# A change to a kernel

A Trainium2 kernel in raw Bass. Each change is traced through the code before it is run; then its result is given, and at the end why.

## The inputs

From the reference program:

~~~python
D_MODEL = 1024
BATCH = 1
SEQ = 512
DEPTH = 2
N_MIXERS = 2
MIX_WIDTH = D_MODEL
X_WIDTH = D_MODEL // 4
N_X_HEADS = 4
X_HEAD_DIM = X_WIDTH // N_X_HEADS
SEQ_MIX_WIDTH = MIX_WIDTH - X_WIDTH
LIN_HEAD_DIM = 128
N_LIN_HEADS = SEQ_MIX_WIDTH // LIN_HEAD_DIM
CONV_WIDTH = 4
CHUNK = 64
SB_HEAD_DIM = 64
N_SB_HEADS = SEQ_MIX_WIDTH // SB_HEAD_DIM
SB_BLOCK = 128
N_MEM = 256
D_FF = 4 * D_MODEL
EPS = 1e-6
N_A_LAYERS = (DEPTH + 1) // 2
N_B_LAYERS = DEPTH // 2
IN_A = 4 * SEQ_MIX_WIDTH + 2 * N_LIN_HEADS + X_WIDTH
IN_B = 3 * SEQ_MIX_WIDTH + X_WIDTH
DEPTH_2 = 1
HG_HEADS = 8
HG_DK = 128
HG_DV = D_MODEL // HG_HEADS
HG_KW = HG_HEADS * HG_DK
HG_VW = HG_HEADS * HG_DV
HG_CHUNK = 32
CONV_WIDTH_2 = D_MODEL
CONV_K = 31
IN_SIZES = (HG_KW, HG_KW, HG_VW, HG_VW, CONV_WIDTH_2, CONV_WIDTH_2, D_MODEL, D_MODEL)
IN_SPLITS = tuple(int(s) for s in np.cumsum(IN_SIZES)[:-1])
N_IN = sum(IN_SIZES)
PEER_HEADS = 8
PEER_NKEYS = 128
PEER_EXPERTS = PEER_NKEYS * PEER_NKEYS
def setup_inputs(seed=0):
    out = dict(first_inputs(seed))
    for name, value in second_inputs(seed + 1).items():
        if name != "x":
            out[name + "_2"] = value
    return out
def setup_inputs(seed=0):
    import zlib
    import numpy as np
    out = dict(_drawn_inputs(seed))
    spreads = {}
    factors = {'mem_norm': 3.521,
     'dt_bias_a': 8.0,
     'ada_b_2': 7.698,
     'norm1_g_2': 8.0,
     'lb_logits_2': 3.765,
     'hg_norm_g_2': 8.0,
     'conv_b_2': 64.0,
     'conv_ln_g_2': 64.0,
     'conv_ln_b_2': 64.0,
     'norm2_g_2': 40.023,
     'final_g_2': 7.812}
    for name, (base, spread) in spreads.items():
        noise = np.random.default_rng([zlib.crc32(name.encode()), seed]).standard_normal(out[name].shape)
        drawn = base * np.exp(spread * noise) if base else spread * noise
        out[name] = jnp.asarray(drawn.astype(out[name].dtype))
    for name, factor in factors.items():
        out[name] = (out[name] * factor).astype(out[name].dtype)
    return out
~~~

## The kernel

This version passes the check below. Parts that the changes do not touch are left out, as marked.

~~~python
from contextlib import ExitStack
import concourse.bass as bass
from concourse import mybir
F32 = mybir.dt.float32
F32R = mybir.dt.float32r
U32 = mybir.dt.uint32
ALU = mybir.AluOpType
ACT = mybir.ActivationFunctionType
AX_X = mybir.AxisListType.X
P = 128
SEQ = 512
D = 1024
DT = D // P
TT = SEQ // P
DEPTH = 2
XW = D // 4
XT = XW // P
# ... lines 18 to 21 left out
LH = MW // P
# ... lines 23 to 25 left out
NMEM = 256
# ... lines 27 to 32 left out
PH = 8
NKEY = 128
TOPK = 16
HP = 2 * PH
RING = 4
UNIT_K = 8
UNIT_N = 256
QUARTERS = 4
QT = FF // P // QUARTERS
HALVES = 4
GATHER = 16
class Tile:
    def __init__(self, sem, n, bank, use):
        self.sem, self.n, self.bank, self.use = sem, n, bank, use
class Unit:
    def __init__(self, u, src, cols):
        self.u, self.slot, self.load = u, u % RING, u // RING + 1
        self.src, self.cols = src, cols
def build(nc, a, out):
    ctx = ExitStack()
    with ctx:
        def sb(name, shape, dt=F32):
            return ctx.enter_context(nc.sbuf_tensor(name, shape, dt))
        def sem(name):
            return ctx.enter_context(nc.semaphore(name))
        ring = sb("weight_ring", [P, RING, UNIT_K * UNIT_N])
        X = sb("residual", [P, DT, SEQ])
        H = sb("normed", [P, DT, SEQ])
# ... lines 61 to 79 left out
        VT = (sum(n for _, n in VROWS) + P - 1) // P
        vec = sb("vector_columns", [P, VT * P])
        ada = sb("ada", [P, 6, DT])
        c_col = sb("silu_c", [P, DT])
# ... lines 84 to 86 left out
        memk = sb("mem_keys", [P, DEPTH, XT, NMEM])
# ... lines 88 to 91 left out
        psum = [ctx.enter_context(nc.psum_tensor(f"bank{i}", [P, 512], F32)) for i in range(8)]
        voff = {}
# ... lines 94 to 102 left out
        landed = [sem(f"weights_landed{i}") for i in range(RING)]
        half_done = sem("half_unit_done")
        psum_full = sem("psum_full")
        bank_out = [sem(f"bank_read{i}") for i in range(8)]
# ... lines 107 to 113 left out
        count = {"aux": 0, "unit": 0}
        uses = [0] * 8
        units = []
        def aux(bank):
            count["aux"] += 1
            uses[bank] += 1
            return Tile(psum_full, count["aux"], bank, uses[bank])
        def unit(src, cols=UNIT_N):
            u = Unit(len(units), src, cols)
            units.append(u)
            return u
        def half_tile(u, half, bank):
            uses[bank] += 1
            return Tile(half_done, 2 * u.u + half + 1, bank, uses[bank])
        def k_major(w):
            return w.rearrange("(k p) n -> p k n", p=P)
        def column_units(w, first, n):
            us = [unit(k_major(w)[:, :, first + UNIT_N * j:first + UNIT_N * (j + 1)]) for j in range(n)]
            return us, [half_tile(u, h, (2 * j + h) % 4) for j, u in enumerate(us) for h in range(2)]
# ... lines 133 to 135 left out
        norms = [aux(4)]
        kv_units, key_tiles, value_tiles = [], [], []
        for l in range(DEPTH):
            uk = unit(k_major(a["w_mem_kv"][l])[:, :, 0:XW])
            uv = unit(k_major(a["w_mem_kv"][l])[:, :, XW:2 * XW])
            kv_units.append((uk, uv))
# ... lines 142 to 149 stand in the diff
                c["turn"].append([aux(6), aux(7)])
                if x + 1 < XH:
                    c["sc"].append([aux(4), aux(5)])
# ... lines 153 to 169 left out
                    m["units"], m["up_tiles"], m["down_tiles"] = uu + du, ut, dt
# ... lines 171 to 180 left out
        memq_tiles = [[half_tile(uses_q, h, 2 + h) for h in range(2)]]
        l2_sums = [aux(4 + i % 4) for i in range(2 * LH)]
        tok_turn = aux(6)
        cross = [plan_cross()]
# ... lines 185 to 191 stand in the diff
                for j in range(GH):
                    if lv:
                        if lv < LEVELS - 1:
                            tx.append(aux(2 * j))
# ... lines 196 to 201 stand in the diff
                d["vturn"].append(aux(2 * j + 1))
            for j in range(GH):
# ... lines 204 to 224 left out
        mlps = [plan_mlp(0)]
# ... lines 226 to 273 left out
        hg[HH - 1]["kv"], hg[HH - 1]["o"] = aux(6), aux(7)
        zga_units, zga_tiles = column_units(w2, Z_GA, D // UNIT_N)
# ... lines 276 to 286 stand in the diff
            row_sums.append([aux(i) for i in range(2)])
            peer_back.append([aux(2 + i) for i in range(2)])
            if n + 2 < TT:
                peer_scores.append([aux(4 + i) for i in range(HP // 4)])
        norms.append(aux(4))
# ... lines 292 to 348 left out
        merged_f = hk_f
        mod_gain = sb("modulated_gain", [P, 2, DT])
        pq_f = region(0, HP)
        key_rows = arena[:, F2:F2 + HP * P].rearrange("p (i d) -> p i d", d=P)
        rows = arena[:, HP * SEQ:HP * SEQ + GATHER * D].rearrange("p (s d) -> p s d", d=D)
        keys_t, score_s, work_a, work_b = [ring[:, i, :] for i in range(4)]
        h_tok = Y[:, :, :].rearrange("p a n -> p (a n)").rearrange("p (t d) -> p t d", d=D)
        y_acc = H[:, :, :].rearrange("p a n -> p (a n)").rearrange("p (t d) -> p t d", d=D)
        tk = sqb[:, :, :].rearrange("p a n -> p (a n)")
        top_v = tk[:, 0:HP * TOPK].rearrange("p (i k) -> p i k", k=TOPK)
        top_i = tk[:, HP * TOPK:2 * HP * TOPK].bitcast(U32).rearrange("p (i k) -> p i k", k=TOPK)
        top_f = tk[:, 2 * HP * TOPK:3 * HP * TOPK].rearrange("p (i k) -> p i k", k=TOPK)
        NE = PH * TOPK
        best = tk[:, 3 * HP * TOPK:3 * HP * TOPK + NE].rearrange("p (h k) -> p h k", k=TOPK)
# ... lines 363 to 365 left out
        e_first, e_second = rs[:, 2 * NE:3 * NE], rs[:, 3 * NE:4 * NE]
        gates = [rs[:, (4 + i) * NE:(5 + i) * NE] for i in range(2)]
        experts = [rs[:, (6 + i) * NE:(7 + i) * NE].bitcast(U32) for i in range(2)]
        expert_w = sb("expert_weight", [P, NE])
# ... lines 370 to 376 stand in the diff
        gate_pass = sb("gate_pass", [P, 1])
        gate_sum = sb("gate_sum", [P, 2, PH])
# ... lines 379 to 411 left out
        ada_ready = sem("ada_ready")
# ... lines 413 to 431 left out
        id_ready = sem("expert_ids_ready")
        soft_in = sem("gate_logits_ready")
        soft_out = sem("gate_exp_ready")
        row_landed = [sem(f"row_landed{i}") for i in range(GATHER)]
        ids_copied = sem("row_ids_copied")
        pass_done = sem("slots_passed")
        row_free = sem("row_free")
        odd_free = sem("odd_row_free")
        diag_ready = sem("diagonals_ready")
        dots_taken = sem("dots_kept")
# ... lines 442 to 448 left out
        def full(eng, t):
            eng.wait_ge(t.sem, t.n)
        def have(eng, t):
            eng.wait_ge(bank_out[t.bank], t.use)
        def free(pe, t):
            if t.use > 1:
                pe.wait_ge(bank_out[t.bank], t.use - 1)
        pre_mlp = [2, 4]
        class Chain:
            def __init__(self, eng, s):
                self.eng, self.s, self.n = eng, s, 0
# ... lines 460 to 463 left out
            def link(self, ins):
                self.eng.wait_ge(self.s, self.mark(ins))
            def wait(self, n):
                self.eng.wait_ge(self.s, n)
# ... lines 468 to 475 left out
        def blk(ap, n):
            return ap[:, n * P:(n + 1) * P]
# ... lines 478 to 484 left out
        for name, _ in VROWS:
# ... lines 486 to 496 left out
        @block.sync
        def _(sp):
            sp.dma_start(x_rows, a["x"].rearrange("o (t p) d -> p (o t) d", p=P)).then_inc(s_x, 16)
            sp.dma_start(mem_rows, a["mem"].rearrange("o (t p) d -> p (o t) d", p=P)).then_inc(s_mem, 16)
            def load(u):
                if u.u >= RING:
                    sp.wait_ge(half_done, 2 * (u.u - RING + 1))
                sp.dma_start(ring[:, u.slot, 0:u.src.shape[1] * u.cols].rearrange("p (k n) -> p k n", n=u.cols),
                             u.src).then_inc(landed[u.slot], 16)
            def load_mlp(l):
                up, down = k_major(a["w_up"][l]), k_major(a["w_down"][l])
                with sp.Fori(0, QUARTERS) as i:
                    for j, u in enumerate(mlps[l]["units"]):
                        src = (up[:, :, bass.ds(i * (4 * UNIT_N) + j * UNIT_N, UNIT_N)] if j < 4 else
                               down[:, bass.ds(i * QT, QT), (j - 4) * UNIT_N:(j - 3) * UNIT_N])
                        sp.wait_ge(half_done, i * 16 + 2 * (u.u - RING + 1))
                        sp.dma_start(ring[:, u.slot, :].rearrange("p (k n) -> p k n", n=UNIT_N),
                                     src).then_inc(landed[u.slot], 16)
            for u in units[:mlps[0]["first"]]:
                load(u)
            load_mlp(0)
# ... lines 518 to 528 stand in the diff
                sp.dma_start(out[0, n * P:(n + 1) * P, :], h_tok[:, n, :]).then_inc(stored, 16)
            sp.wait_ge(stored, 16 * TT)
        @block.gpsimd
        def _(pool):
# ... lines 533 to 553 left out
            for g, d in enumerate(delta):
                for lv in range(LEVELS):
                    for j in range(GH):
                        if lv == 0:
                            have(pool, d["prep"][j][3])
                        else:
                            full(pool, d["X"][lv - 1][j])
                            if lv == 1:
                                pool.wait_ge(unit_ready, g * GH + j + 1)
# ... lines 563 to 580 left out
            for h in range(HH):
                for lv in range(LEVELS):
                    half = 1 << lv
# ... lines 584 to 590 left out
                    pool.tensor_tensor(dif[:, :, half:], b[:, :, half:], mid, ALU.subtract).then_inc(h_sub, 1)
# ... lines 592 to 596 left out
            phase = 0
            for n in range(TT):
                for table in (a["peer_u_2"][0], a["peer_v_2"][0]):
                    if phase % 2 == 0 and n:
                        pool.wait_ge(odd_free, PH + n * NE // 2)
                    with pool.Fori(0, PH // 2) as i:
                        pool.wait_ge(pass_done, i * 9 + (phase * 36 + 1))
                        pool.wait_ge(id_ready, i + (n * (PH // 2) + 1))
                        pool.tensor_tensor(gate_pass[:], zeros[:, 0:1], zeros[:, 0:1], ALU.add).then_inc(pass_done, 1)
# ... lines 606 to 624 left out
        def _(pe):
            nrm = [0]
            def norm_sum(t, width=SEQ, sq=None):
                i = nrm[0]
                nrm[0] += 1
                free(pe, t)
                for k in range(DT):
                    pe.wait_ge(sq_ready, DT * i + k + 1)
                    m = pe.matmul(psum[t.bank][:, 0:width], ones[:], sq[:, k, :] if sq is not None else
                                  sqb[:, k % 2, 0:width], start=k == 0, stop=k == DT - 1)
                    if k < DT - 1:
                        m.then_inc(sq_used, 1)
                    else:
                        m.then_inc(psum_full, 1)
            def block_of(u, k, c, n=P):
                return ring[:, u.slot, k * u.cols + c:k * u.cols + c + n]
            def project(us, tiles, rhs, width=SEQ, ready=None):
                for j, u in enumerate(us):
                    pe.wait_ge(landed[u.slot], 16 * u.load)
                    for h in range(2):
                        t = tiles[2 * j + h]
                        free(pe, t)
                        for k in range(DT):
                            if ready and j == 0 and h == 0:
                                ready(k)
                            m = pe.matmul(psum[t.bank][:, 0:width], block_of(u, k, h * P), rhs[:, k, :],
                                          start=k == 0, stop=k == DT - 1)
                        m.then_inc(half_done, 1)
            pre = [0]
            def normed(k):
                pe.wait_ge(norm_out, DT * pre[0] + k + 1)
            def turn(t, parts):
                free(pe, t)
                at = 0
                for src in parts:
                    r, c = src.shape
                    m = pe.transpose(psum[t.bank][0:c, at:at + r], src, ident[0:r, 0:r])
                    at += r
                m.then_inc(psum_full, 1)
            def cross_attention(l):
                c = cross[l]
                q, kk, vv = memq_of[l], memk[:, l], memv[:, l]
                def scores(x):
                    r = slice((x % 2) * XD, (x % 2) * XD + XD)
                    for b in range(2):
# ... lines 670 to 675 left out
                        m.then_inc(psum_full, 1)
# ... lines 677 to 679 left out
                for x in range(XH):
# ... lines 681 to 692 left out
                    m.then_inc(psum_full, 1)
            def head_sums(tiles, base):
                for i, t in enumerate(tiles):
                    free(pe, t)
                    pe.wait_ge(hs_ready, base + i + 1)
                    pe.matmul(psum[t.bank][:], ones[:], sqb[:, i % 2, :], start=True, stop=True).then_inc(psum_full, 1)
            def split_product(u, h, w, t, a_hi, a_lo, ready):
# ... lines 700 to 705 left out
                m.then_inc(half_done, 1)
            def mlp(l):
                m = mlps[l]
                with pe.Fori(0, QUARTERS) as i:
                    for j, u in enumerate(m["units"]):
                        up = j < 4
                        a_hi, a_lo = (in_hi, in_lo) if up else (hid_hi, hid_lo)
                        for h in range(2):
# ... lines 714 to 716 left out
                            def ready(k):
# ... lines 718 to 736 left out
            for l in range(DEPTH):
                uk, uv = kv_units[l]
                project([uk], key_tiles[l], mem_n, NMEM, normed if l == 0 else None)
                pe.wait_ge(landed[uv.slot], 16 * uv.load)
                for n in range(2):
                    t = value_tiles[l][n]
                    free(pe, t)
                    for k in range(DT):
                        m = pe.matmul(psum[t.bank][:, 0:XW], mem_n[:, k, n * P:(n + 1) * P], block_of(uv, k, 0, XW),
# ... lines 746 to 760 stand in the diff
            pe.wait_ge(landed[head_unit.slot], 16 * head_unit.load)
            for h, t in enumerate(head_tiles):
                free(pe, t)
# ... lines 764 to 766 left out
                m.then_inc(half_done, 1)
# ... lines 768 to 773 left out
            for g, d in enumerate(delta):
                heads = range(g * GH, (g + 1) * GH)
                for j, h in enumerate(heads):
                    gb, kk, qk, bb = d["prep"][j]
                    free(pe, gb)
                    pe.matmul(psum[gb.bank][:], ident[0:LH, h:h + 1].to_broadcast([LH, P]), gc6, start=True,
                              stop=True).then_inc(psum_full, 1)
                    if j == 0 and g == 0:
                        pe.wait_ge(hn_out, 2 * LH)
                    for t, rhs in ((kk, k_f), (qk, q_f)):
                        free(pe, t)
                        for n in range(TT):
                            m = pe.matmul(blk(psum[t.bank], n), blk(k_f[:, h, :], n), blk(rhs[:, h, :], n), start=True,
                                          stop=True)
                        m.then_inc(psum_full, 1)
# ... lines 789 to 794 stand in the diff
                        free(pe, t)
                        pe.wait_ge(lvl_ready, (g * LEVELS + lv) * GH + j + 1)
                        for n in range(TT):
# ... lines 798 to 803 stand in the diff
                        t = d["UX"][lv][j]
                        if lv == 1:
                            pe.wait_ge(unit_ready, g * GH + j + 1)
                        free(pe, t)
                        have(pe, d["X"][lv][j])
                        if lv < LEVELS - 1:
# ... lines 810 to 812 left out
                            m.then_inc(psum_full, 1)
                        for n in range(TT):
                            m = pe.matmul(blk(psum[t.bank], n), blk(X_t[j], n), blk(U_t[j], n), start=True, stop=True)
                        m.then_inc(psum_full, 1)
# ... lines 817 to 819 left out
                for j, h in enumerate(heads):
# ... lines 821 to 826 left out
                    m.then_inc(psum_full, 1)
# ... lines 828 to 832 left out
                    m.then_inc(psum_full, 1)
# ... lines 834 to 836 left out
            for n, st in enumerate(scan):
                for g in range(2):
                    if n:
# ... lines 840 to 845 left out
                        m.then_inc(psum_full, 1)
                for g in range(2):
# ... lines 848 to 857 left out
                    m.then_inc(psum_full, 1)
                    if n < TT - 1:
# ... lines 860 to 865 left out
                        m.then_inc(psum_full, 1)
            head_sums(o_sums, 2 * LH)
            def mixed(l):
                def ready(k):
# ... lines 870 to 907 left out
            for h in range(SH):
# ... lines 909 to 911 left out
                for j, t in enumerate(stick[h]["sum"]):
# ... lines 913 to 917 left out
                    m.then_inc(psum_full, 1)
# ... lines 919 to 925 left out
                m.then_inc(psum_full, 1)
# ... lines 927 to 940 left out
            m.then_inc(psum_full, 1)
            norm_sum(ln_var)
            project(yb_units, yb_tiles, Y, ready=lambda k: pe.wait_ge(ln_out, k + 1))
            def hgrn_kv(h):
# ... lines 945 to 950 left out
                m.then_inc(psum_full, 1)
            def hgrn_out(h):
# ... lines 953 to 962 left out
                m.then_inc(psum_full, 1)
# ... lines 964 to 966 left out
            for h in range(HH):
                u, t = zg_units[h // 2], zg_tiles[h]
                pe.wait_ge(landed[u.slot], 16 * u.load)
# ... lines 970 to 972 left out
                m.then_inc(half_done, 1)
# ... lines 974 to 977 left out
                m.then_inc(psum_full, 1)
                if h:
                    hgrn_kv(h - 1)
                for lv in range(LEVELS):
# ... lines 982 to 987 left out
                    m.then_inc(psum_full, 1)
# ... lines 989 to 995 left out
            project(zga_units, zga_tiles, H)
            pre[0] += 1
# ... lines 998 to 1023 stand in the diff
                    free(pe, t)
                    pe.matmul(psum[t.bank][:], zeros[:], level_mask[:, 0:TT, :].rearrange("p l c -> p (l c)"), start=True, stop=False)
                with pe.Fori(0, PH) as i:
                    for k in range(1, TOPK, 2):
                        if k == 1:
                            pe.wait_ge(diag_ready, i + (n * PH + 1))
                        pe.wait_ge(row_landed[k], i * 16 + 16 * ((2 * n + 1) * PH + 1))
# ... lines 1031 to 1034 left out
                for t, c in zip(row_sums[n], (0, 512)):
                    pe.matmul(psum[t.bank][:], ident[:], y_acc[:, 0, c:c + 512], start=False, stop=False)
                    pe.matmul(psum[t.bank][:], ident[:], y_acc[:, 1, c:c + 512], start=False, stop=True).then_inc(psum_full, 1)
                for i in range(2):
# ... lines 1039 to 1045 stand in the diff
                    for j in range(4):
                        if n == 0:
                            normed(4 * i + j)
                    turn(out_turn[n][i], [blk(H[:, 4 * i + j, :], n) for j in range(4)])
        @block.scalar
        def _(act):
            ch = Chain(act, act_chain)
            for dst, src in row_parts:
                act.dma_start(dst, src).then_inc(s_vec, 16)
# ... lines 1055 to 1059 left out
            def norm_scale(t, src, ready, width=SEQ, scale=1.0 / D, sq=None):
                i = nrm[0]
                nrm[0] += 1
                for k in range(DT):
                    ready(act, k)
                    if k >= 2 and sq is None:
                        act.wait_ge(sq_used, (DT - 1) * i + k - 1)
                    act.activation(sqb[:, k % 2, 0:width] if sq is None else sq[:, k, :], src[:, k, :],
                                   ACT.Square).then_inc(sq_ready, 1)
                full(act, t)
                act.activation(rstd[:, 0, 0:width], psum[t.bank][:, 0:width], ACT.Ln, bias=eps[:, 0:1],
                               scale=scale).then_inc(bank_out[t.bank], 1)
                have(act, t)
                act.activation(rstd[:, 0, 0:width], rstd[:, 0, 0:width], ACT.Exp, scale=-0.5).then_inc(rstd_ready, 1)
            def head_scale(tiles, base, src, scale, ready=None, tail=None):
# ... lines 1075 to 1083 left out
                for i in range(len(tiles)):
                    if ready:
                        ready(i)
                    act.activation(sqb[:, i % 2, :], src[:, i, :], ACT.Square).then_inc(hs_ready, 1)
# ... lines 1088 to 1090 left out
            def take(t, dst, func=ACT.Copy, width=SEQ, rows=slice(0, P)):
                full(act, t)
                act.activation(dst, psum[t.bank][rows, 0:width], func).then_inc(bank_out[t.bank], 1)
# ... lines 1094 to 1106 left out
            def branch_out(tiles, t):
                def ready(eng, k):
# ... lines 1109 to 1111 left out
            def mlp(l):
                m = mlps[l]
                for k in range(DT):
                    act.wait_ge(norm_out, DT * pre_mlp[l] + k + 1)
                    act.activation(in_hi[:, k, :], H[:, k, :], ACT.Copy).then_inc(in_high, 1)
# ... lines 1117 to 1123 left out
                def added(eng, k):
                    t = m["down_tiles"][k]
                    eng.wait_ge(bank_out[t.bank], t.use + 4 * (QUARTERS - 1))
# ... lines 1127 to 1268 left out
            norm_scale(ln_var, Y, lambda eng, k: eng.wait_ge(centered, k + 1))
# ... lines 1270 to 1299 left out
            act.activation(Y[:, :, :], Y[:, :, :], ACT.Silu).then_inc(gate2_ready, 1)
            for k, t in enumerate(zga_tiles):
# ... lines 1302 to 1322 stand in the diff
                    act.wait_ge(act_in, n)
                    act.activation(expert_w[:], expert_w[:], ACT.Gelu).then_inc(act_out, 1)
                    for i, t in enumerate(row_sums[n - 1]):
                        take(t, y_sum[:, 512 * i:512 * (i + 1)])
            log_exp_table()
            norm_scale(norms[5], X, lambda eng, k: eng.wait_ge(x_ready, 4 * DT + 1))
# ... lines 1329 to 1331 left out
        def _(dve):
# ... lines 1333 to 1335 left out
            def take(t, dst, width=SEQ, rows=slice(0, P)):
                full(dve, t)
                dve.tensor_copy(dst, psum[t.bank][rows, 0:width]).then_inc(bank_out[t.bank], 1)
# ... lines 1339 to 1344 left out
            def add_branch(gain):
# ... lines 1346 to 1348 left out
                for k in range(DT + 1):
# ... lines 1350 to 1352 left out
                    if k:
                        ch.wait(marks[k - 1])
                        dve.tensor_tensor(X[:, k - 1, :], X[:, k - 1, :], Y[:, k - 1, :], ALU.add).then_inc(x_ready, 1)
            def mlp(l):
                m = mlps[l]
                for k in range(DT):
                    dve.wait_ge(in_high, DT * l + k + 1)
                    dve.tensor_tensor(in_lo[:, k, :], H[:, k, :], f32(in_hi[:, k, :]), ALU.subtract).then_inc(in_split, 1)
                ch.link(dve.memset(Y[:, :, :], 0.0))
                if l == 0:
                    dve.sem_inc(up_ready, 2)
                with dve.Fori(0, QUARTERS) as i:
# ... lines 1365 to 1370 left out
                    for k, t in enumerate(m["down_tiles"]):
                        dve.wait_ge(t.sem, i * 16 + t.n)
                        dve.tensor_tensor(Y[:, k, :], Y[:, k, :], psum[t.bank][:], ALU.add).then_inc(bank_out[t.bank], 1)
# ... lines 1374 to 1391 left out
            for k in range(DT):
                take(x_turn[k], X[:, k, :])
            for j, t in enumerate(vec_turn):
                r = min(P, VN - j * P)
                take(t, vec[:, j * P:j * P + r], width=r)
# ... lines 1397 to 1405 stand in the diff
            for i, t in enumerate(qkv_tiles):
                have(dve, t)
                src = conv_pad[:, i % 4, :]
                ch.link(dve.tensor_scalar(qkv[i], src[:, 0:SEQ], vcol("conv_w_a", i), None, ALU.mult))
# ... lines 1410 to 1425 left out
            src, dst = gtmp[1], gtmp[2]
            for lv in range(LEVELS):
# ... lines 1428 to 1437 left out
                src, dst = dst, (gtmp[3] if dst is gtmp[2] else gtmp[2])
# ... lines 1439 to 1449 left out
            for g, d in enumerate(delta):
# ... lines 1451 to 1474 left out
                for j in range(GH):
                    dve.wait_ge(lvl_ready, (g * LEVELS) * GH + j + 1)
# ... lines 1477 to 1480 left out
                for lv in range(1, LEVELS):
                    for j in range(GH):
                        if lv < LEVELS - 1:
                            t = d["TX"][lv][j]
                            full(dve, d["UX"][lv][j])
                            dve.tensor_tensor(T_t[j], T_t[j], psum[t.bank][:], ALU.subtract).then_inc(bank_out[t.bank], 1)
# ... lines 1487 to 1492 stand in the diff
                    dve.tensor_tensor(chunks(B_t[j]), chunks(psum[t.bank]), bc_last(bg_tok[:, :, h], P), ALU.mult)
                    dve.tensor_tensor(chunks(kdec_f[:, h, :]), chunks(psum[t.bank]), bc_last(kdec_tok[:, h, :], P),
# ... lines 1495 to 1521 left out
            for h in range(LH):
# ... lines 1523 to 1526 left out
                dve.tensor_tensor(H[:, h, :], q_f[:, h, :], gate_f[:, h, :], ALU.mult).then_inc(mix_ready, 1)
# ... lines 1528 to 1533 left out
            def softplus(h):
                for j, t in enumerate(stick[h]["z"]):
# ... lines 1536 to 1539 left out
                    dve.scalar_tensor_tensor(dst, psum[t.bank][:, j * P:], 0.0, stick_tmp[:, j, j * P:], ALU.max,
                                             ALU.add).then_inc(bank_out[t.bank], 1)
# ... lines 1542 to 1562 left out
            dve.tensor_tensor(lb[:, 0, :], vec[:, l0:l0 + DT], lb[:, 0, :], ALU.subtract).then_inc(lb_exp, 1)
# ... lines 1564 to 1625 left out
            src, dst = b4, f4
            for lv in range(LEVELS + 1):
                h = 1 << lv
                if lv == LEVELS:
                    dve.tensor_copy(dst, src).then_inc(cum_ready, 1)
# ... lines 1631 to 1633 left out
                src, dst = dst, src
# ... lines 1635 to 1652 left out
            for h in range(HH):
# ... lines 1654 to 1661 left out
                def pairs(lv):
                    half = 1 << lv
# ... lines 1664 to 1672 left out
                    dve.tensor_tensor(v[0][:, :, half:], v[3][:, :, half:], v[1][:, :, half:], ALU.mult).then_inc(h_pairs, 1)
# ... lines 1674 to 1695 left out
            for k, t in enumerate(ya_tiles):
# ... lines 1697 to 1700 left out
                dve.tensor_tensor(merged_f[:, k, :], merged_f[:, k, :], yb_f[:, k, :], ALU.add).then_inc(merged, 1)
            for k, t in enumerate(wo_tiles):
                full(dve, t)
# ... lines 1704 to 1710 stand in the diff
            sums = work_b[:, 0:SG * TOPK * TOPK]
            def best16(groups, val, idx, src, left):
                for lo in (0, 8):
                    cur = src if lo == 0 else left
                    for i in range(groups):
                        ch.mark(dve.max(val[:, i, lo:lo + 8], cur[:, i, :]))
                    m = ch.n
# ... lines 1718 to 1723 left out
            def search(n, g):
                halves = slice(2 * SG * g, 2 * SG * (g + 1))
                heads = slice(SG * g, SG * (g + 1))
                es = slice(SG * g * TOPK, SG * (g + 1) * TOPK)
                ne = SG * TOPK
                best16(2 * SG, top_v[:, halves, :], top_i[:, halves, :], s3[:, halves, :], left_keys)
                ch.link(dve.tensor_copy(top_f[:, halves, :], top_i[:, halves, :]))
                pair = top_v[:, halves, :].rearrange("p (h s) k -> p h s k", s=2)
                grid = [P, SG, TOPK, TOPK]
                ch.link(dve.tensor_tensor(sums.rearrange("p (h x y) -> p h x y", x=TOPK, y=TOPK),
                                          pair[:, :, 0, :].unsqueeze(3).to_broadcast(grid),
                                          pair[:, :, 1, :].unsqueeze(2).to_broadcast(grid), ALU.add))
                best16(SG, best[:, heads, :], pos_u[:, heads, :], sums.rearrange("p (h c) -> p h c", c=TOPK * TOPK), left_sums)
                pos2 = pos_u[:, heads, :].rearrange("p h k -> p (h k)")
                ids = top_f[:, halves, :].rearrange("p (h s) k -> p h s k", s=2)
                hit = sums.rearrange("p (e x) -> p e x", x=TOPK)
                hit4 = sums.rearrange("p (h k x) -> p h k x", k=TOPK, x=TOPK)
                for side, dst in ((0, e_first), (1, e_second)):
                    ch.link(dve.tensor_scalar(part_u[:, es], pos2, 4 if side == 0 else 15, None,
                                              ALU.logical_shift_right if side == 0 else ALU.bitwise_and))
                    ch.link(dve.tensor_copy(part_f[:, es], part_u[:, es]))
                    ch.link(dve.tensor_tensor(hit, bc_mid(iota16[:], ne), bc_last(part_f[:, es], TOPK), ALU.is_equal))
                    ch.link(dve.tensor_tensor(hit4, hit4, ids[:, :, side, :].unsqueeze(2).to_broadcast(grid), ALU.mult))
                    ch.link(dve.tensor_reduce(dst[:, es], hit, AX_X, ALU.add))
                ch.link(dve.scalar_tensor_tensor(e_first[:, es], e_first[:, es], float(NKEY), e_second[:, es], ALU.mult,
                                                 ALU.add))
# ... lines 1750 to 1772 stand in the diff
                ch.link(dve.tensor_reduce(gate_sum[:, 0, :], g3, AX_X, ALU.add))
                ch.link(dve.reciprocal(gate_sum[:, 1, :], gate_sum[:, 0, :]))
# ... lines 1775 to 1781 left out
                phase = 2 * n + 1
                for g in range(PH // SG):
                    with dve.Fori(0, SG) as i:
                        at = GATHER + phase * NE + g * SG * TOPK
                        dve.wait_ge(row_free, i * TOPK + at)
                        dve.tensor_scalar(row_w[:], expert_w[:, bass.ds(i * TOPK + g * SG * TOPK, TOPK)], 1.0, None,
                                          ALU.mult).then_inc(w_copied, 1)
                        dve.wait_ge(w_copied, i + (n * PH + g * SG + 1))
                        dve.wait_ge(odd_free, i * (TOPK // 2) + (PH + (n * PH + g * SG) * TOPK // 2))
# ... lines 1791 to 1793 left out
                        for k in range(0, TOPK, 2):
                            dve.wait_ge(row_free, i * TOPK + (at + k - 2))
                            dve.wait_ge(row_landed[k], i * 16 + 16 * (phase * PH + g * SG + 1))
                            part = y_acc[:, k // 2 % 2, :]
                            dve.scalar_tensor_tensor(part, rows[:, k, :], row_w[:, k:k + 1], part, ALU.mult, ALU.add).then_inc(
# ... lines 1799 to 1804 left out
                dve.wait_ge(row_free, GATHER + (phase + 1) * NE)
                dve.sem_inc(y_ready, 1)
# ... lines 1807 to 1815 left out
            dve.sem_inc(x_ready, 1)
# ... lines 1817 to 1836 left out
~~~

## The check

Each version is built for the chip and then run in the instruction-level simulator with its race detector on. The run must end, and the outputs must be finite and agree with the reference within bounds. A version can fail by a data race, a semaphore race, a deadlock, NaN or inf, wrong values, a read of memory that it has not written, or a refusal by the build. The simulator fills memory that was never written with NaN and refuses most reads of bytes that still belong to an earlier tile. The race detector takes semaphore waits and drains, with what follows from them, as order. Queue order serves between TensorE's matmuls and transposes, except in the row-tile case below; on another engine it does not order a compute instruction's write after an earlier compute instruction's read, whatever the distance. It also counts as data races, when nothing orders them, two engines on one PSUM bank and 32-partition quadrant, reads included; two matmuls from different row tiles of one tiling mode into one bank and quadrant; and two Pool instructions in which different Q7 cores both read or both write the same 16 partitions, the cores being counted from each operand's start partition. A wait on an engine's compute instruction covers its earlier compute instructions. Most reads of SBUF or PSUM bytes last written under another tensor's name are refused, padding included.

## Change 1, to the kernel above

~~~diff
--- before.py
+++ after.py
@@ -142,8 +142,6 @@
             key_tiles.append([half_tile(uk, h, h) for h in range(2)])
             value_tiles.append([half_tile(uv, h, 2 + h) for h in range(2)])
         ADA_N = 6 * D // P
-        ada_units = [unit(k_major(a["ada_w_2"][0])[:, :, UNIT_N * j:UNIT_N * (j + 1)]) for j in range(ADA_N // 2)]
-        ada_tile = half_tile(ada_units[-1], 1, 5)
         def plan_cross():
             c = {"sc": [[aux(4), aux(5)]], "turn": [], "out": []}
             for x in range(XH):
@@ -185,7 +183,7 @@
         GH = 3
         delta = []
         for g in range(LH // GH):
-            d = {"prep": [[aux(4 * (j % 2) + b) for b in range(4)] for j in range(GH)], "X": [], "TX": [], "UX": []}
+            d = {"prep": [[aux(4 * (j % 2) + b) for b in range(4)] for j in range(GH)], "X": [], "TX": [], "UX": [], "ada": []}
             for lv in range(LEVELS):
                 d["X"].append([aux(2 * j) for j in range(GH)])
                 tx, ux = [], []
@@ -196,6 +194,10 @@
                         ux.append(aux(2 * j + 1))
                 d["TX"].append(tx)
                 d["UX"].append(ux)
+                per = ADA_N // 2 // (LH // GH)
+                d["ada"].append([unit(k_major(a["ada_w_2"][0])[:, :, UNIT_N * j:UNIT_N * (j + 1)])
+                                 for j in range(g * per + 2 * lv, g * per + min(2 * lv + 2, per))])
+            d["ada_tile"] = half_tile([u for us in d["ada"] for u in us][-1], 1, 7)
             d["kturn"], d["vturn"], d["u"], d["w"] = [], [], [], []
             for j in range(GH):
                 d["kturn"].append(aux(2 * j))
@@ -276,11 +278,19 @@
         hg_sums = [aux(4 + h % 4) for h in range(HH)]
         ya_units, ya_tiles = column_units(a["w_a_2"][0], 0, D // UNIT_N)
         wo_units, wo_tiles = column_units(a["w_out_2"][0], 0, D // UNIT_N)
+        key_turn = [aux(4 + i) for i in range(HP // 4)]
         norms.append(aux(4))
-        pq_units, pq_tiles = column_units(a["peer_wq_2"][0], 0, HP * P // UNIT_N)
-        key_turn = [aux(4 + i) for i in range(HP // 4)]
-        tok_turns = [[aux(2 * (n % 2) + i) for i in range(2)] for n in range(TT)]
-        peer_scores = [[aux(4 + i) for i in range(HP // 4)] for n in range(2)]
+        SG = 2
+        pq_units, pq_tiles, tok_turns, peer_scores = [], [], [], [[]]
+        wq = k_major(a["peer_wq_2"][0])
+        for g in range(PH // SG):
+            for j in range(SG * g, SG * (g + 1)):
+                pq_units.append(unit(wq[:, :, UNIT_N * j:UNIT_N * (j + 1)]))
+                pq_tiles += [half_tile(pq_units[-1], h, (2 * j + h) % 4) for h in range(2)]
+            if g == 0:
+                tok_turns = [[aux(2 * (n % 2) + i) for i in range(2)] for n in range(TT)]
+            peer_scores[0].append(aux(4 + g))
+        peer_scores.append([aux(4 + i) for i in range(HP // 4)])
         peer_back = []
         row_sums = []
         for n in range(TT):
@@ -370,7 +380,7 @@
         iota16 = sb("iota16", [P, TOPK])
         iota_i = sb("iota16_int", [P, TOPK], mybir.dt.int32)
         row_ids = sb("row_ids", [P, 2, TOPK], U32)
-        dots = sb("dots", [P, 2, TOPK])
+        dots = sb("dots", [P, TOPK])
         row_w = sb("row_weights", [P, TOPK])
         y_sum = y_acc[:, 2, :]
         diag = y_acc[:, 3, :].rearrange("p (k c) -> p k c", c=P)
@@ -518,11 +528,13 @@
             for u in units[mlps[0]["first"] + 8 * QUARTERS:mlps[1]["first"]]:
                 load(u)
             load_mlp(1)
-            for u in units[mlps[1]["first"] + 8 * QUARTERS:]:
+            for u in units[mlps[1]["first"] + 8 * QUARTERS:pq_units[0].u]:
                 load(u)
             for t in ya_tiles:
                 have(sp, t)
             sp.dma_start(key_rows, a["peer_keys_2"].rearrange("o h s n d -> n (o h s) d")).then_inc(s_keys, 16)
+            for u in pq_units:
+                load(u)
             for n in range(TT):
                 have(sp, out_turn[n][0])
                 have(sp, out_turn[n][1])
@@ -746,15 +758,6 @@
                                       start=k == 0, stop=k == DT - 1)
                     m.then_inc(half_done, 1)
             pre[0] += 1
-            pe.wait_ge(ada_ready, 1)
-            free(pe, ada_tile)
-            for j, u in enumerate(ada_units):
-                pe.wait_ge(landed[u.slot], 16 * u.load)
-                for h in range(2):
-                    for k in range(DT):
-                        m = pe.matmul(psum[ada_tile.bank][:, 2 * j + h:2 * j + h + 1], block_of(u, k, h * P),
-                                      c_col[:, k:k + 1], start=k == 0, stop=k == DT - 1)
-                    m.then_inc(half_done, 1)
             norm_sum(norms[1])
             project(qkv_units, qkv_tiles, H, ready=normed)
             project(gate_units, gate_tiles, H)
@@ -789,6 +792,19 @@
                     free(pe, bb)
                     pe.matmul(psum[bb.bank][:], ident[0:LH, h:h + 1].to_broadcast([LH, P]), beta6, start=True,
                               stop=True).then_inc(psum_full, 1)
+                def modulation(lv):
+                    t = d["ada_tile"]
+                    if lv == 0:
+                        pe.wait_ge(ada_ready, 1)
+                        free(pe, t)
+                    for i, u in enumerate(d["ada"][lv]):
+                        pe.wait_ge(landed[u.slot], 16 * u.load)
+                        for h in range(2):
+                            c = 2 * (2 * lv + i) + h
+                            for k in range(DT):
+                                m = pe.matmul(psum[t.bank][:, c:c + 1], block_of(u, k, h * P), c_col[:, k:k + 1],
+                                              start=k == 0, stop=k == DT - 1)
+                            m.then_inc(half_done, 1)
                 for lv in range(LEVELS):
                     for j in range(GH):
                         t = d["X"][lv][j]
@@ -798,6 +814,7 @@
                             m = pe.matmul(blk(psum[t.bank], n), blk(B_t[j], n), blk(T_t[j], n) if lv else ident[:],
                                           start=True, stop=True)
                         m.then_inc(psum_full, 1)
+                    modulation(lv)
                     if not lv:
                         continue
                     for j in range(GH):
@@ -998,26 +1015,31 @@
             head_sums(hg_sums, 3 * LH)
             project(ya_units, ya_tiles, hq_f, ready=lambda k: pe.wait_ge(mix_ready, LH + k + 1))
             project(wo_units, wo_tiles, merged_f, ready=lambda k: pe.wait_ge(merged, k + 1))
-            norm_sum(norms[4])
-            project(pq_units, pq_tiles, H, ready=normed)
-            pre[0] += 1
             pe.wait_ge(s_keys, 16)
             for i, t in enumerate(key_turn):
                 turn(t, [key_rows[:, 4 * i + j, :] for j in range(4)])
-            for n in range(TT):
-                for i in range(2):
-                    turn(tok_turns[n][i], [blk(H[:, 4 * i + j, :], n) for j in range(4)])
-            for t in key_turn + pq_tiles:
+            norm_sum(norms[4])
+            def key_scores(n, i):
+                t = peer_scores[n][i]
+                free(pe, t)
+                for x in pq_tiles[4 * i:4 * i + 4]:
+                    have(pe, x)
+                for j in range(4):
+                    m = pe.matmul(blk(psum[t.bank], j), blk(pq_f[:, 4 * i + j, :], n), blk(keys_t, 4 * i + j), start=True,
+                                  stop=True)
+                m.then_inc(psum_full, 1)
+            for t in key_turn:
                 have(pe, t)
-            def key_scores(n):
-                for i, t in enumerate(peer_scores[n]):
-                    free(pe, t)
-                    for j in range(4):
-                        m = pe.matmul(blk(psum[t.bank], j), blk(pq_f[:, 4 * i + j, :], n), blk(keys_t, 4 * i + j), start=True,
-                                      stop=True)
-                    m.then_inc(psum_full, 1)
-            for n in range(2):
-                key_scores(n)
+            for g in range(PH // SG):
+                project(pq_units[SG * g:SG * (g + 1)], pq_tiles[2 * SG * g:2 * SG * (g + 1)], H, ready=normed if g == 0 else None)
+                if g == 0:
+                    for n in range(TT):
+                        for i in range(2):
+                            turn(tok_turns[n][i], [blk(H[:, 4 * i + j, :], n) for j in range(4)])
+                key_scores(0, g)
+            pre[0] += 1
+            for i in range(HP // 4):
+                key_scores(1, i)
             pe.sem_inc(odd_free, PH)
             for n in range(TT):
                 for t in row_sums[n]:
@@ -1039,7 +1061,8 @@
                     have(pe, row_sums[n][i])
                     turn(peer_back[n][i], [y_sum[:, (4 * i + j) * P:(4 * i + j + 1) * P] for j in range(4)])
                 if n + 2 < TT:
-                    key_scores(n + 2)
+                    for i in range(HP // 4):
+                        key_scores(n + 2, i)
             norm_sum(norms[5])
             for n in range(TT):
                 for i in range(2):
@@ -1302,21 +1325,23 @@
                 take(t, zga_f[:, k, :], ACT.Sigmoid)
             log_exp_table()
             head_scale(hg_sums, 3 * LH, hq_f, 1.0 / P, lambda i: have(act, hg[i]["o"]))
-            norm_scale(norms[4], X, lambda eng, k: have(eng, wo_tiles[k]))
-            for i, t in enumerate(pq_tiles):
-                take(t, pq_f[:, i, :])
             for i, t in enumerate(key_turn):
                 take(t, keys_t[:, 512 * i:512 * (i + 1)])
-            for n in range(TT):
-                for i in range(2):
-                    take(tok_turns[n][i], h_tok[:, n, 512 * i:512 * (i + 1)])
+            norm_scale(norms[4], X, lambda eng, k: have(eng, wo_tiles[k]))
+            for g in range(PH // SG):
+                for i in range(2 * SG * g, 2 * SG * (g + 1)):
+                    take(pq_tiles[i], pq_f[:, i, :])
+                if g == 0:
+                    for n in range(TT):
+                        for i in range(2):
+                            take(tok_turns[n][i], h_tok[:, n, 512 * i:512 * (i + 1)])
+                take(peer_scores[0][g], score_s[:, 512 * g:512 * (g + 1)])
             for n in range(TT + 1):
                 if n:
                     act.wait_ge(soft_in, 4 * n)
                     act.activation(gates[(n - 1) % 2], gates[(n - 1) % 2], ACT.Exp).then_inc(soft_out, 1)
-                if n < TT:
-                    if n:
-                        act.wait_ge(id_ready, 4 * n)
+                if 0 < n < TT:
+                    act.wait_ge(id_ready, 4 * n)
                     for i, t in enumerate(peer_scores[n]):
                         take(t, score_s[:, 512 * i:512 * (i + 1)])
                 if n:
@@ -1397,9 +1422,6 @@
             for k in range(DT):
                 take(mem_turn[k], mem_f[:, k, :], width=NMEM)
             normalize(mem_f, mem_n, lambda k: vcol("mem_norm", k), NMEM)
-            full(dve, ada_tile)
-            dve.tensor_tensor(ada[:].rearrange("p a k -> p (a k)"), psum[ada_tile.bank][:, 0:ADA_N],
-                              vec[:, voff["ada_b_2"]:voff["ada_b_2"] + ADA_N], ALU.add).then_inc(bank_out[ada_tile.bank], 1)
             dve.memset(conv_pad[:, :, 0:CONV_A - 1], 0.0)
             normalize(X, H, lambda k: vcol("norm_pre_mix", k))
             qkv = [q_f[:, i, :] for i in range(LH)] + [k_f[:, i, :] for i in range(LH)] + [v_f[:, i, :] for i in range(LH)]
@@ -1487,6 +1509,12 @@
                         t = d["UX"][lv][j]
                         full(dve, t)
                         dve.tensor_tensor(U_t[j], U_t[j], psum[t.bank][:], ALU.subtract).then_inc(bank_out[t.bank], 1)
+                t = d["ada_tile"]
+                full(dve, t)
+                per = ADA_N // (LH // GH)
+                b0 = voff["ada_b_2"] + g * per
+                dve.tensor_tensor(ada[:].rearrange("p a k -> p (a k)")[:, g * per:(g + 1) * per], psum[t.bank][:, 0:per],
+                                  vec[:, b0:b0 + per], ALU.add).then_inc(bank_out[t.bank], 1)
                 for j, h in enumerate(heads):
                     t = d["kturn"][j]
                     full(dve, t)
@@ -1704,7 +1732,6 @@
                 dve.scalar_tensor_tensor(X[:, k, :], psum[t.bank][:], ada[:, 2, k:k + 1], X[:, k, :], ALU.mult,
                                          ALU.add).then_inc(bank_out[t.bank], 1)
             modulate(1)
-            SG = 2
             s3 = score_s.rearrange("p (i c) -> p i c", c=P)
             left_keys = work_a[:, 0:2 * SG * P].rearrange("p (i c) -> p i c", c=P)
             left_sums = work_a[:, 0:SG * TOPK * TOPK].rearrange("p (h c) -> p h c", c=TOPK * TOPK)
@@ -1750,23 +1777,33 @@
                 dve.tensor_copy(experts[n % 2][:, es], e_first[:, es]).then_inc(id_ready, 1)
                 dve.tensor_tensor(gates[n % 2][:, es].rearrange("p (h k) -> p h k", k=TOPK), best[:, heads, :],
                                   best[:, heads, 0:1].to_broadcast([P, SG, TOPK]), ALU.subtract).then_inc(soft_in, 1)
-            for t in tok_turns[0] + tok_turns[1] + tok_turns[2] + tok_turns[3] + peer_scores[0]:
+            for t in tok_turns[0] + tok_turns[1] + tok_turns[2] + tok_turns[3]:
                 have(dve, t)
             dve.sem_inc(row_free, GATHER)
-            for g in range(PH // SG):
-                search(0, g)
+            have(dve, peer_scores[0][0])
+            search(0, 0)
+            def row_dots(n, first, count):
+                phase = 2 * n
+                with dve.Fori(0, count) as i:
+                    dve.wait_ge(dots_taken, i + (n * PH + first + 1))
+                    for k in range(TOPK):
+                        dve.wait_ge(row_landed[k], i * 16 + 16 * (phase * PH + first + 1))
+                        dve.tensor_tensor_reduce(rows[:, k, :], rows[:, k, :], h_tok[:, n, :], 1.0, 0.0, ALU.mult, ALU.add,
+                                                 dots[:, k:k + 1]).then_inc(row_free, 1)
+                    dve.wait_ge(row_free, i * TOPK + (GATHER + phase * NE + (first + 1) * TOPK))
+                    dve.tensor_scalar(expert_w[:, bass.ds(i * TOPK + first * TOPK, TOPK)], dots[:], 1.0, None,
+                                      ALU.mult).then_inc(dots_taken, 1)
+            dve.sem_inc(dots_taken, 1)
             for n in range(TT):
-                phase = 2 * n
-                with dve.Fori(0, PH // 2) as i:
-                    for half in range(2):
-                        for k in range(TOPK):
-                            dve.wait_ge(row_landed[k], i * 32 + 16 * (phase * PH + half + 1))
-                            dve.tensor_tensor_reduce(rows[:, k, :], rows[:, k, :], h_tok[:, n, :], 1.0, 0.0, ALU.mult, ALU.add,
-                                                     dots[:, half, k:k + 1]).then_inc(row_free, 1)
-                        dve.wait_ge(row_free, i * (2 * TOPK) + (GATHER + phase * NE + (half + 1) * TOPK))
-                        dve.tensor_scalar(expert_w[:, bass.ds(i * (2 * TOPK) + half * TOPK, TOPK)], dots[:, half, :], 1.0, None,
-                                          ALU.mult).then_inc(dots_taken, 1)
-                dve.wait_ge(dots_taken, PH * (n + 1))
+                if n:
+                    row_dots(n, 0, PH)
+                else:
+                    for g in range(PH // SG):
+                        row_dots(n, SG * g, SG)
+                        if g + 1 < PH // SG:
+                            have(dve, peer_scores[0][g + 1])
+                            search(0, g + 1)
+                dve.wait_ge(dots_taken, PH * (n + 1) + 1)
                 dve.sem_inc(act_in, 1)
                 g3 = gates[n % 2].rearrange("p (h k) -> p h k", k=TOPK)
                 dve.wait_ge(soft_out, n + 1)
~~~

### Trace

1. The hunks in order:
 - Planning: 24 `ada_units` and bank-5 `ada_tile` go away.
 - `delta`: each group gets `d["ada"]` units and `d["ada_tile"]` on bank 7.
 - Peer plan: `key_turn` (banks 4-7) moves before `norms[4]`; `pq_units` are planned in four groups with `tok_turns` after group 0 and one `peer_scores[0]` tile per group.
 - `dots` shrinks to [P, TOPK].
 - Sync queue: pq loads move behind the `key_rows` load.
 - TensorE: the old ada block is removed, `modulation(lv)` is added, and key turns come before `norm_sum(norms[4])`, with projection and scores interleaved.
 - ScalarE: key takes come first, then the norm, then takes per group including scores into `score_s`.
 - VectorE: the ada add is split by group, `SG` is hoisted, and `search` is interleaved with `row_dots` on `dots_taken`.

2. Ada counts. MW is 768 by the reference's sizes, so LH = 6, GH = 3 and there are 2 groups. ADA_N = 48, so `per` = 12 units a group. `range(g*per + 2*lv, g*per + min(2*lv+2, per))` gives, for g=0, units 0,1 at lv 0, 6,7 at lv 3 and 10,11 at lv 5; a seventh level would be empty. The line defining `LEVELS` is left out; the `min` and the 128-wide blocks fit 7. Columns c = 2*(2*lv+i)+h run 0..23. VectorE reads `psum[..][:, 0:per]` with its own per = 24, and writes `ada` columns 0..23 and 24..47. These agree.

3. Bank 7 in the delta. Is another tile alive there? Prep with j=1 uses banks 4-7; X and TX use 0, 2, 4 and UX uses 1, 3, 5. The ada tile is planned after prep, and `free(pe, t)` waits until the reader of prep's bank-7 tile has incremented. VectorE waits `half_done` for the group's last unit before reading, and the next use of bank 7 waits for its `bank_out` increment. Each column group starts with `start=k == 0` and finishes before the next one, so cleared written-bits lose no partial sum (the Trainium skill's PSUM page: only bits are cleared, not data). The removed `wait_ge(ada_ready, 1)` returns at lv 0. This suspicion closes.

4. Order of `psum_full` counts in the peer part. The plan order is key_turn ×4, norms[4], eight tok_turns, peer_scores[0][0], [0][1], [0][2], [0][3], then peer_scores[1]. TensorE issues the turns, `norm_sum(norms[4])`, project g=0, tok_turns, `key_scores(0, 0)`, and so on to `key_scores(1, i)`. The counts match. Projection increments `half_done` only, in unit order. ScalarE takes in the same order, so no wait cycle shows.

5. Where do the key takes land? ScalarE now runs, before the norm and before any pq take, `take(t, keys_t[:, 512 * i:512 * (i + 1)])`. The unchanged line is `keys_t, score_s, work_a, work_b = [ring[:, i, :] for i in range(4)]`. So `keys_t` is all 2048 columns of ring slot 0, and `score_s` is slot 1. Both are weight ring slots.

6. Who else writes slot 0 in that window? There are HP*P/UNIT_N = 8 pq units, with slots `u % RING`: each slot gets two of them. `load(u)` fills `ring[:, u.slot, ...]` (8*256 = 2048 columns), after `sp.wait_ge(half_done, 2 * (u.u - RING + 1))`. For the first four pq units, that is completion of the four `wo_units`. Exactly one of those four has slot 0.

7. Is that load ordered with the ScalarE take? The load's preconditions are the ya tiles' `bank_out`, and `half_done` for the wo unit four earlier. Neither involves a key take. The take waits `psum_full` for `key_turn[i]`, which TensorE issues after `project(wo_units, ...)` and `wait_ge(s_keys, 16)`. TensorE waits `landed` for the first pq units only later, inside `project(pq_units...)`, after the key turns. So the take does not wait for the load's landing, nor the load for the take. The DMA write of slot 0 and the ScalarE write of slot 0 are unordered. The old code took keys after all pq_tiles, whose `full` followed the last projection; that order went with the move.

8. Could `for t in key_turn: have(pe, t)` close it? It stops TensorE before the pq projection until the takes are done. That orders the second four pq loads behind the takes, as those wait for `half_done` of the first four. The first slot-0 load remains uncovered. The second slot-0 load then overwrites `keys_t` with peer_wq weights anyway, so key scores would be wrong even on a lucky schedule.

9. The scores in group 0. After units 0 and 1 of pq, TensorE reads `blk(keys_t, 4 * i + j)` in slot 0. Loads of units 4 and 5 wait only for units 0 and 1, so if either has slot 0 it overlaps this read. ScalarE then writes `score_s[:, 0:512]`, slot 1, while one of units 2..7 is still loading or being read there. VectorE's `search(0, 0)` writes `work_a` and `work_b`, slots 2 and 3, with no wait on the remaining pq projections. Further overlap of the same kind.

10. `row_dots` counts. For n=0, first=2, i=1: `row_landed` is 16 + 16*3 = 64 (fourth head) and `row_free` is 16 + 16 + 3*16 = 80 = GATHER + 4*16. Both are right. `dots_taken` starts at 1, so head m waits for m+1, and the closing wait is 8*(n+1)+1. The single `dots` buffer is guarded. The pool loop's `id_ready` i+1 matches one search per trip. Any other reader of `dots_taken` is in left-out lines.

11. Weighing. The delta and `row_dots` parts hold up in printed lines. The early use of ring slots as `keys_t` and `score_s`, while pq units still stream through the ring, leaves a DMA write against a ScalarE write on slot 0 with no semaphore between them. The race detector reports this before any output comparison; wrong values would be the second consequence. The forecast is a data race on the weight ring.

Verdict before the run: it fails with a data race (chance of passing: 3 in 100).

### Result

The version failed with a data race.

~~~text
RaceCondition: Single-core race (core 0)
WRITE(weight_ring) without proper synchronization with prior op WRITE(weight_ring) that updates weights_landed0 to 688, but this WRITE only waited on weights_landed0 >= 672. The prior op is SDMA packets on HWDGE queue of SP (qSPDynamicHW) engines 0,1,2,3,4,5,6,7,8,9,10,11,12,13,14,15 (#170 on engine 0).
Prior Instruction I-422 :  SP DMACopy wait:S[half_unit_done]>=330 out=[dt.float32@weight_ring_set:[[8192, 128], [256, 8], [1, 256]]] in=[dt.float32@in_peer_wq_2_set:[[2048, 128], [262144, 8], [1, 256]]] queue=qSPDynamicHW mode=Copy oob_is_err=True cce_op=AluOpType.bypass single_packet=False ant_dge_precooked=True  update:S[weights_landed0]+=16
Current Instruction I-10972 : ACT Activation wait:S[psum_full]>=481 out=[dt.float32@weight_ring_set:[[8192, 128], [1, 512]]] in=[dt.float32@bank4_set:[[512, 128], [1, 512]], 0, 1, 0] func=ActivationFunctionType.Copy  update:S[bank_read4]++1
~~~

## Trying a fix

Step 7 found it: I-422 loads unit 168 (330 = 2 * 165, 688 = 43 * 16) while I-10972 takes `key_turn[0]` into `keys_t`. Steps 8 and 9 add the rest. Keys need space outside the ring; score takes and search scratch must wait for the last projection.

~~~diff
--- before.py
+++ after.py
@@ -360,4 +360,5 @@
         mod_gain = sb("modulated_gain", [P, 2, DT])
         pq_f = region(0, HP)
+        early_keys = arena[:, F2:F2 + HP * P]
         key_rows = arena[:, F2:F2 + HP * P].rearrange("p (i d) -> p i d", d=P)
         rows = arena[:, HP * SEQ:HP * SEQ + GATHER * D].rearrange("p (s d) -> p s d", d=D)
@@ -1026,5 +1027,6 @@
                     have(pe, x)
                 for j in range(4):
-                    m = pe.matmul(blk(psum[t.bank], j), blk(pq_f[:, 4 * i + j, :], n), blk(keys_t, 4 * i + j), start=True,
+                    keys = keys_t if n else early_keys
+                    m = pe.matmul(blk(psum[t.bank], j), blk(pq_f[:, 4 * i + j, :], n), blk(keys, 4 * i + j), start=True,
                                   stop=True)
                 m.then_inc(psum_full, 1)
@@ -1327,5 +1329,5 @@
             head_scale(hg_sums, 3 * LH, hq_f, 1.0 / P, lambda i: have(act, hg[i]["o"]))
             for i, t in enumerate(key_turn):
-                take(t, keys_t[:, 512 * i:512 * (i + 1)])
+                take(t, early_keys[:, 512 * i:512 * (i + 1)])
             norm_scale(norms[4], X, lambda eng, k: have(eng, wo_tiles[k]))
             for g in range(PH // SG):
@@ -1336,4 +1338,7 @@
                         for i in range(2):
                             take(tok_turns[n][i], h_tok[:, n, 512 * i:512 * (i + 1)])
+            full(act, peer_scores[0][-1])
+            act.activation(keys_t, early_keys, ACT.Copy)
+            for g in range(PH // SG):
                 take(peer_scores[0][g], score_s[:, 512 * g:512 * (g + 1)])
             for n in range(TT + 1):
~~~

Each key take overwrites only the `key_rows` columns its turn has read. The copy into slot 0 waits for the last projection and the last early score; the score takes then order search, gathers and `key_scores(1, i)` behind it. No tile count or allocation changes. The remaining risks are other uses of the arena at `F2`, and faults in left-out readers of `dots_taken` or in the modulation, which the first race may hide. Chance of passing: 77 in 100.

The patched version passed the check.

The run confirms the placement and the order in the simulator; the patched version was not run on a chip. The patch cures the fault. Early keys stay outside the ring, and the copy into slot 0 waits for the last projection and the last early score. TensorE still interleaves the group scores. Given up is the overlap of the score takes and `search(0, 0)` with the remaining pq projections. No run tested the `full` line or the copy alone.

## Why change 1 failed

The rule is the check's and the message's: a DMA's write and another engine's write to the same bytes need an order that comes from semaphore waits or drains. Before the change the key takes followed all `pq_tiles`, and `full` on the last of those tiles meant that every pq load had landed and been used.

A chip would be harmed: the Trainium skill's architecture overview calls unsynchronised access to one memory a real hazard. By the code, the second slot-0 pq load also overwrites the keys before later groups' scores (not run).

The trace in hindsight. The forecast was right, and steps 5 to 7 decided it. Step 2's "fit 7" is a guess, since the `LEVELS` line is left out; with 6 levels all 12 units of a group are issued too. Step 10's check of `dots_taken` leaves any other readers in left-out lines. The further overlaps of steps 8 and 9 were not reported in the failing version, whose run stopped at the first race. The patched version has none of them: the early scores read keys outside the ring, and keys, scores and search scratch enter the slots only after the last pq projection. It keeps the modulation and `row_dots` code, so its pass supports steps 2, 3, 4 and 10 in the simulator.

To carry over. When a change moves writes into views that alias a weight ring earlier, list the loads still to come for each slot and check that each of them either has landed and been used before the view's first write, or is ordered after the view's last use.
